# A change to a kernel

A Trainium2 kernel in Tile. Each change is traced through the code before it is run; then its result is given, and at the end why.

## The inputs

From the reference program:

~~~python
D_MODEL = 1024
BATCH = 1
SEQ = 512
DEPTH = 2
CHUNK = 64
Q_BLOCK = 128
PLE_DIM = 256
D_FF = 2816
CONV_DIM = 512
CONV_GROUPS = 8
CONV_K = 3
N_HEADS = 8
NOPE_DIM = 128
ROPE_DIM = 64
V_DIM = 128
Q_LORA = 384
KV_LORA = 256
ROPE_THETA = 10000.0
EPS = 1e-6
QK_DIM = NOPE_DIM + ROPE_DIM
ATTN_SCALE = QK_DIM ** -0.5
IN_SPLITS = (CONV_DIM, CONV_DIM, CONV_DIM, Q_LORA, KV_LORA, ROPE_DIM, D_MODEL, D_MODEL)
IN_COLS = sum(IN_SPLITS)
kernel_name = "hybrid_conv_mla_macaron_ple_trunk"
_drawn_inputs = setup_inputs
def setup_inputs(seed: int = 0) -> dict:
    key = jax.random.key(seed)
    ks = jax.random.split(key, 24)
    f32 = jnp.float32
    def w(k, shape, fan_in):
        return jax.random.normal(k, shape, f32) * (fan_in ** -0.5)
    def gain(k, shape):
        return 1.0 + 0.05 * jax.random.normal(k, shape, f32)
    x = jax.random.normal(ks[0], (BATCH, SEQ, D_MODEL), f32)
    p = jax.random.normal(ks[1], (DEPTH, BATCH, SEQ, PLE_DIM), f32)
    offset = jax.random.randint(ks[2], (BATCH, 1), 0, 4096, dtype=jnp.int32)
    positions = offset + jnp.arange(SEQ, dtype=jnp.int32)[None, :]
    return {
        "x": x,
        "p": p,
        "positions": positions,
        "ffn1_norm": gain(ks[3], (DEPTH, D_MODEL)),
        "ffn1_w_gu": w(ks[4], (DEPTH, D_MODEL, 2 * D_FF), D_MODEL),
        "ffn1_w_down": w(ks[5], (DEPTH, D_FF, D_MODEL), D_FF),
        "mix_norm": gain(ks[6], (DEPTH, D_MODEL)),
        "w_in": w(ks[7], (DEPTH, D_MODEL, IN_COLS), D_MODEL),
        "conv_w": w(ks[8], (DEPTH, CONV_K, CONV_DIM), CONV_K),
        "w_conv_out": w(ks[9], (DEPTH, CONV_DIM, D_MODEL), CONV_DIM),
        "q_norm": gain(ks[10], (DEPTH, Q_LORA)),
        "kv_norm": gain(ks[11], (DEPTH, KV_LORA)),
        "w_uq": w(ks[12], (DEPTH, Q_LORA, N_HEADS * QK_DIM), Q_LORA),
        "w_ukv": w(ks[13], (DEPTH, KV_LORA, N_HEADS * (NOPE_DIM + V_DIM)), KV_LORA),
        "w_mla_out": w(ks[14], (DEPTH, N_HEADS * V_DIM, D_MODEL), N_HEADS * V_DIM),
        "w_o": w(ks[15], (DEPTH, D_MODEL, D_MODEL), D_MODEL),
        "ffn2_norm": gain(ks[16], (DEPTH, D_MODEL)),
        "ffn2_w_gu": w(ks[17], (DEPTH, D_MODEL, 2 * D_FF), D_MODEL),
        "ffn2_w_down": w(ks[18], (DEPTH, D_FF, D_MODEL), D_FF),
        "ple_norm": gain(ks[19], (DEPTH, D_MODEL)),
        "w_ple_gate": w(ks[20], (DEPTH, D_MODEL, D_MODEL), D_MODEL),
        "w_ple_proj": w(ks[21], (DEPTH, PLE_DIM, D_MODEL), PLE_DIM),
        "final_norm": gain(ks[22], (D_MODEL,)),
    }
def setup_inputs(seed=0):
    import zlib
    import numpy as np
    out = dict(_drawn_inputs(seed))
    spreads = {}
    factors = {'q_norm': 8.0, 'kv_norm': 8.0, 'ple_norm': 5.139}
    for name, (base, spread) in spreads.items():
        noise = np.random.default_rng([zlib.crc32(name.encode()), seed]).standard_normal(out[name].shape)
        drawn = base * np.exp(spread * noise) if base else spread * noise
        out[name] = __import__('jax').numpy.asarray(drawn.astype(out[name].dtype))
    for name, factor in factors.items():
        out[name] = (out[name] * factor).astype(out[name].dtype)
    return out
~~~

## The kernel

This version passes the check below. Parts that the changes do not touch are left out, as marked.

~~~python
import math
from contextlib import ExitStack, nullcontext
import concourse.bass as bass
import concourse.tile as tile
from concourse import mybir
from concourse._compat import with_exitstack
from concourse.masks import make_identity
F32 = mybir.dt.float32
F32R = mybir.dt.float32r
I32 = mybir.dt.int32
AF = mybir.ActivationFunctionType
ALU = mybir.AluOpType
AX = mybir.AxisListType
P = 128
# ... lines 15 to 17 left out
ROPE = 64
VD = 128
EPS = 1e-6
# ... lines 21 to 27 stand in the diff
    def __init__(self, nc, src, sp, wp):
        self.nc, self.src, self.sp, self.wp = nc, src, sp, wp
        self.halves = []
        self.tiles = None
        self.ahead = []
    def buffer(self, name):
        return self.sp.tile([P, 1024], F32, tag="st", name=name)
    def raw(self, tiles, step=1024, between=(), first=None):
        i = len(self.halves)
        self.halves.append(tiles)
        st = self.buffer(f"st{i}")
# ... lines 39 to 43 left out
    def load_ahead(self, between, first=None):
        tiles = []
        self.ahead.append((tiles, self.raw(tiles, 512, between, first), 512))
    def split(self, src, step=1024):
        i = self.n_split = getattr(self, "n_split", -1) + 1
        hi = self.wp.tile([P, 1024], F32R, tag="wh", name=f"wh{i}")
        lo = self.wp.tile([P, 1024], F32R, tag="wl", name=f"wl{i}")
        for c in range(0, 1024, step):
            w = slice(c, c + step)
            if i == c == 0:
                self.nc.vector.tensor_copy(hi[:, w], src[:, w])
            else:
                self.nc.scalar.copy(hi[:, w], src[:, w])
            last = self.nc.vector.tensor_tensor(lo[:, w], src[:, w], hi[:, w].bitcast(F32), ALU.subtract)
        self.last_split = last.ins
        return hi, lo
    def close(self):
        self.tiles = None
    def fill(self):
        return 0 if self.tiles is None else len(self.tiles) % 8
# ... lines 64 to 67 left out
    def get(self, *tiles):
        c = self.fill()
        assert self.fits(len(tiles))
        if c == 0:
            if self.ahead:
                self.tiles, st, step = self.ahead.pop(0)
            else:
                self.tiles = []
                st, step = self.raw(self.tiles), 1024
            self.hi, self.lo = self.split(st, step)
        self.tiles += tiles
        w = slice(c * P, (c + len(tiles)) * P)
        return self.hi[:, w], self.lo[:, w]
# ... lines 81 to 86 left out
    def kept(self, tiles, buffer):
        res = []
        st = self.raw(tiles)
        for c in range(0, 1024, 512):
            hi, lo = buffer(f"kh{c}", F32R), buffer(f"kl{c}", F32R)
            self.nc.scalar.copy(hi, st[:, c:c + 512])
            self.nc.vector.tensor_tensor(lo, st[:, c:c + 512], hi.bitcast(F32), ALU.subtract)
            res.append((hi, lo))
        return res
    def wide(self, name, l, k, f):
        return [(name, l, k * P, f * 512 + i * P) for i in range(4)]
# ... lines 98 to 105 stand in the diff
        W = self.W
# ... lines 107 to 128 stand in the diff
    for i, tiles in enumerate(halves):
        for j, (name, l, r, c) in enumerate(tiles):
            a = arrays[name][l]
            cs = (c,) if isinstance(c, int) else c
# ... lines 133 to 137 left out
def trunk_kernel(ctx, tc, dims, x, p, positions, gains, rope_c, final_row, weights, out):
    nc = tc.nc
    S, D, DEPTH, PD, DFF, CONV, QL, KL = dims
    KD = D // P
    NT = S // P
    assert S == 512
    cp = ctx.enter_context(tc.tile_pool(name="cp", bufs=1))
    gp = ctx.enter_context(tc.tile_pool(name="gp", bufs=N_BIG))
    sp = ctx.enter_context(tc.tile_pool(name="sp", bufs=N_RAW))
# ... lines 147 to 162 stand in the diff
            return nc.vector.tensor_tensor(lo, src, hi.bitcast(F32), ALU.subtract)
        else:
            nc.scalar.activation(hi, src, AF.Copy, scale=scale)
            return nc.vector.scalar_tensor_tensor(lo, src, scale, hi.bitcast(F32), ALU.mult, ALU.subtract)
    def mm3(ps, w, v, first, last):
        (wh, wl), (vh, vl) = w, v
        nc.tensor.matmul(ps, wh, vh, start=first, stop=False)
        nc.tensor.matmul(ps, wh, vl, start=False, stop=False)
        nc.tensor.matmul(ps, wl, vh, start=False, stop=last)
    def proj(tiles, vs, name, ps=None):
        ps = PS(name) if ps is None else ps
        o = ps[:, :vs[0][0].shape[1]]
# ... lines 175 to 182 stand in the diff
                for ps, (wh, _) in zip(pss, ws):
                    nc.tensor.matmul(ps, wh, vh, start=True, stop=False)
                for ps, (_, wl) in zip(pss, ws):
                    nc.tensor.matmul(ps, wl, vh, start=False, stop=False)
                for ps, (wh, _) in zip(pss, ws):
                    nc.tensor.matmul(ps, wh, vl, start=False, stop=False)
                continue
            for ps, w in zip(pss, ws):
                mm3(ps, w, (vh, vl), k == 0, k == len(vs) - 1)
        return pss
    ones = cp.tile([P, P], F32R, tag="ones", name="ones")
# ... lines 194 to 204 left out
    for nm, layers, width in (("ffn1", DEPTH, D), ("mix", DEPTH, D), ("ffn2", DEPTH, D), ("ple", DEPTH, D),
                              ("q", DEPTH, QL), ("kv", DEPTH, KL), ("conv", 3 * DEPTH, CONV)):
# ... lines 207 to 210 left out
    def gain(nm, l, k):
        c = col_at[nm, l] + k
        return cols[:, c:c + 1]
    h = [cp.tile([P, S], F32, tag=f"h{k}", name=f"h{k}") for k in range(KD)]
    class Squares:
        def __init__(self, name):
            self.name, self.acc = name, None
        def add(self, t):
            w = t.shape[1]
            if self.acc is None:
                self.acc = G(self.name + "acc")[:, :w]
                nc.scalar.activation(self.acc, t, AF.Square)
                return
            sq = G(self.name + "sq")[:, :w]
            nc.scalar.activation(sq, t, AF.Square)
# ... lines 226 to 234 stand in the diff
        nc.scalar.activation(r, ps, AF.Abs_reciprocal_sqrt, scale=1.0 / n, bias=eps_t)
        nc.scalar.activation(t, r, AF.Square)
        nc.scalar.activation(ms, ps, AF.Identity, scale=1.0 / n, bias=eps_t)
# ... lines 238 to 251 stand in the diff
    warm = cp.tile([P, 1], F32, tag="warm", name="warm")
    nc.scalar.activation(warm, eps_t, AF.Copy)
    idle = PS("idle")
    for i in range(12):
        nc.tensor.matmul(idle[:, :P], ones.bitcast(F32), ones.bitcast(F32), start=True, stop=True)
    pt_w = [max(2, NT - j) * P for j in range(NT)]
    pt_z = [pt_w[j] - (NT - j) * P for j in range(NT)]
    def turned_tiles(name):
        out = []
        for p_ in "hl":
            t = [G(f"{name}pt{p_}{i}", F32R) for i in range(3)]
            t = [t[0], t[1][:, :pt_w[1]], t[2][:, :pt_w[2]], t[2][:, pt_w[2]:]]
            for j in range(NT):
                if pt_z[j]:
                    nc.vector.memset(t[j][:, :pt_z[j]].bitcast(F32), 0.0)
            out.append(t)
        return out
    cosT = cp.tile([P, S], F32, tag="cosT", name="cosT")
    sinT = cp.tile([P, S], F32, tag="sinT", name="sinT")
    def rotary():
# ... lines 272 to 287 left out
        for n_, c_ in ((big, c2[0] * 2 ** 15), (big, c2[1] * 2 ** 15), (sml, c2[0]), (big, c2[2] * 2 ** 15), (sml, c2[1]),
                       (big, c2[3] * 2 ** 15), (sml, c2[2]), (big, c2[4] * 2 ** 15), (sml, c2[3])):
# ... lines 290 to 298 left out
        nc.scalar.activation(sinT, ang, AF.Sin, scale=rc[:, 1:2])
    class Halved:
        def __init__(self, nm, l, name):
# ... lines 302 to 307 stand in the diff
        def own(self, j, xs, parts=False):
            H = S // 2
            left, right = slice(0, H), slice(H, S)
            x, t = G(f"{self.name}x{j}"), G(f"{self.name}t{j}")
            nc.scalar.mul(x, h[j], gain(self.nm, self.l, j))
            nc.vector.tensor_tensor(t[:, left], x[:, right], x[:, left], ALU.subtract)
# ... lines 314 to 320 stand in the diff
            H = S // 2
            left, right = slice(0, H), slice(H, S)
            k = j + KD // 2
            x, t, th, tl, parts = self.half.pop(j)
            y, u = G(f"{self.name}y{j}"), G(f"{self.name}u{j}")
            x_ins = nc.scalar.mul(y, h[k], gain(self.nm, self.l, k))
            nc.vector.tensor_tensor(t[:, right], y[:, right], x[:, right], ALU.subtract)
            nc.vector.tensor_tensor(u[:, left], t[:, right], x[:, left], ALU.add)
# ... lines 329 to 383 stand in the diff
        W.close()
        acts = {}
        ys = Halved(nm, l, name)
        n_whole = 4 if first else 0 if early > 2 else 2
        n0 = n_whole // 2
        def finish(n, f, c, src, t):
            i = 2 * n + f
            at = slice(c * H, (c + 1) * H)
            nc.vector.tensor_tensor(t, src, r[:, at].unsqueeze(1).to_broadcast([P, 2, H]), ALU.mult)
            nc.scalar.activation(t[:, 0, :], t[:, 0, :], AF.Silu)
            whole = i in acts
            if not whole:
                acts[i] = G(f"{name}an{i}")
            nc.vector.tensor_tensor(acts[i][:, at], t[:, 1, :], t[:, 0, :], ALU.mult)
# ... lines 398 to 404 stand in the diff
            if n_whole == 0:
                if j < 0:
                    ys.own(k, xs, True)
                elif j < early:
                    ys.other(j, xs)
                if k == KD - 2:
                    for n, j in ((0, 1), (0, 5), (1, 1)):
                        sevens.split(n, j)
# ... lines 413 to 444 stand in the diff
            ps = PS(f"{name}pd{f0}_{m}") if ps is None else ps
            for f in range(f0, f1):
                mm3(ps, W.get((nm + "_w_down", l, f * P, m * P)), acts[f], first_ and f == f0, last and f == f1 - 1)
            if last:
# ... lines 449 to 490 stand in the diff
            for o, i in ((a, a + 32), (a + 32, a)):
                nc.scalar.copy(t2[o:o + 32, :], src[i:i + 32, :])
        nc.vector.tensor_tensor(t1, src, cos, ALU.mult)
# ... lines 494 to 496 left out
    def mixer(l):
        name = f"m{l}"
        W.close()
        xs, acc = normed("mix", l, name)
        o_b, o_c, o_v = 0, CONV, 2 * CONV
        o_q = 3 * CONV
        o_kv = o_q + QL
        o_kr = o_kv + KL
# ... lines 505 to 511 stand in the diff
                t = G(f"{name}{nm}t{k}")
                nc.vector.tensor_tensor(t, ps, r, ALU.mult)
                ts.append(t)
                sq.add(t)
            return ts, sq.parts()
        def lat_norm(ts, acc, nm, scale=1.0):
            rl = rms(acc, len(ts) * P, name + nm, scale)
# ... lines 519 to 525 stand in the diff
            if k % 4 == 0:
                wa, wb = W.halves_of(*kr_cols[k:k + 4])
            t = slice(k % 4 * P, (k % 4 + 1) * P)
            nc.tensor.matmul(pkr, wa[:, t], vh, start=k == 0, stop=False)
# ... lines 530 to 537 left out
        qt = lat_scale(lat_in(o_q, QL, "q"), "q")
        kvt = lat_norm(*kvt, "kv")
        krt = rope(krn, cosT, sinT, name + "kr")
        ys = Halved("mix", l, name)
# ... lines 542 to 567 stand in the diff
            nc.vector.tensor_tensor(t, src, r[:, at].unsqueeze(1).to_broadcast([P, 2, S // 2]), ALU.mult)
            for w in range(2):
                i = 4 * n + 2 * f + w
                if gates[i] is None:
                    gates[i] = G(f"{name}g{i}")
                nc.scalar.activation(gates[i][:, at], t[:, w, :], AF.Sigmoid)
# ... lines 574 to 579 stand in the diff
                self.heads = (2 * pr, 2 * pr + 1)
                self.turned, self.q2, self.kn, self.qn, self.v = None, {}, {}, {}, None
            def q_rope(self):
                ps = proj(W.col("w_uq", l, tuple(hd * (NOPE + ROPE) + NOPE for hd in self.heads), QL), qc, self.n + "qr")
                self.turned = rope(ps, cosT, sinT, self.n + "qr")
# ... lines 585 to 598 left out
            def values(self):
                vs = []
# ... lines 601 to 612 left out
            def keys_queries(self, turned=None):
                last = W.pairs_fit(2, 10)
# ... lines 615 to 621 left out
                    if t == 0 and turned:
                        turned()
# ... lines 624 to 648 stand in the diff
            e = [G(f"{n}e{i}") for i in range(3)]
            e = [e[0][:, :P], e[1][:, :2 * P], e[0][:, P:], e[2]]
            sm = ep.tile([P, 16], F32, tag="sm", name=n + "sm")
            (qh, ql), (kh, kl), q2 = qk.qn[t], qk.kn[t], qk.q2[t]
            for i in range(NT):
                q = slice(i * P, (i + 1) * P)
                n_ = max(2, i + 1) * P
# ... lines 656 to 678 left out
        def mix_v(pr, t, qk):
            n = f"{name}o{pr}{t}"
            ps = PS(n + "av")
            for j in range(NT):
                vh, vl = qk.v[j // 2]
                c = (j % 2) * 256 + t * VD
                o = ps[:, S - pt_h[j].shape[1]:]
                nc.tensor.matmul(o, vh[:, c:c + VD], pt_h[j], start=j == 0, stop=False)
                nc.tensor.matmul(o, vh[:, c:c + VD], pt_l[j], start=False, stop=False)
                nc.tensor.matmul(o, vl[:, c:c + VD], pt_h[j], start=False, stop=j == NT - 1)
            return split(ps, n + "o")
        mla_cols = [W.col("w_mla_out", l, m * P, N_HEADS * VD) for m in range(KD)]
        mla_ps = []
        def mla_part(m, k0, k1):
            if k0 == 0:
                mla_ps.append(PS(f"{name}mop{m}"))
# ... lines 695 to 727 left out
        for m in range(KD):
            mla_part(m, N_HEADS - 2 if m < 3 else 0, N_HEADS)
            t = m_b[m]
# ... lines 731 to 736 stand in the diff
    def ple_parts(l, name):
        pt = []
        for k in range(PD // P):
            t = G(f"{name}pi{k}")
            nc.sync.dma_start(out=t, in_=p[l, k * P:(k + 1) * P, :])
            pt.append(split(t, f"{name}p{k}"))
        return pt
# ... lines 744 to 750 stand in the diff
            g = rp.tile([P, S], F32, tag="w", name=f"{name}g{m}")
            nc.vector.tensor_tensor(g, pg, r, ALU.mult)
            nc.scalar.activation(g, g, AF.Sigmoid)
# ... lines 754 to 760 stand in the diff
            if m == 1:
                r = rms(acc, D, name)
                add(0)
            if m >= 1:
                add(m)
    def rms_cols(ss, n, name, bias=None):
        fr = cp.tile([P, 16], F32, tag=name, name=name)
        ms, r, t = (fr[:, 4 * j:4 * j + n] for j in range(3))
        first = nc.scalar.activation(r, ss, AF.Abs_reciprocal_sqrt, scale=1.0 / D, bias=eps_t if bias is None else bias)
        nc.vector.tensor_scalar(ms, ss, 1.0 / D, EPS if bias is None else bias, ALU.mult, ALU.add)
        nc.vector.tensor_tensor(t, r, r, ALU.mult)
        nc.vector.scalar_tensor_tensor(t, t, -0.5, ms, ALU.mult, ALU.mult)
        nc.vector.scalar_tensor_tensor(r, t, 1.5, r, ALU.add, ALU.mult)
# ... lines 774 to 779 stand in the diff
        for f in range(NF):
            nc.sync.dma_start(out=rows[f], in_=final_row[:, f * 512:(f + 1) * 512].to_broadcast([P, 512]))
# ... lines 782 to 788 left out
        def all_tokens(w_name, f, vs, nm, after=None):
            pss = [PS(f"{name}{nm}{f}_{t}") for t in range(NT)]
# ... lines 791 to 813 left out
        sums = cp.tile([P, 4 * NT], F32, tag="sums", name="sums")
        done = {}
        def add(t, f, ps, at=slice(0, 512), part=None):
            g = G(f"{name}g{t}_{f}")[:, at]
            w = at.stop - at.start
            gate = nc.scalar.activation(g, ps[:, :w], AF.Sigmoid, scale=r[:, t:t + 1])
# ... lines 820 to 836 left out
        def scaled_by_act(t, f, rt, dma):
            nc.scalar.activation(hg[t], hg[t], AF.Copy, scale=rt)
# ... lines 839 to 845 stand in the diff
        kept, tiles = [], sum((W.wide("w_ple_gate", l, k, 1) for k in range(KD)), [])
        def between(k):
# ... lines 848 to 856 left out
        pss = all_tokens("w_ple_gate", 0, xs, "pg", between)
        r, _ = rms_cols(between.ss[:, :NT], NT, name + "r")
# ... lines 859 to 867 left out
        for t in range(NT):
            n = 2 if t == NT - 1 else 1
            H = 512 // n
            for i in range(n):
                at = slice(i * H, (i + 1) * H)
# ... lines 873 to 909 left out
def kernel(**inputs):
# ... lines 911 to 915 left out
    S, D = x.shape[1:]
    DEPTH, PD = ins["p"].shape[0], ins["p"].shape[3]
# ... lines 918 to 936 left out
    args = [nc.dram_tensor(n, a.shape, mybir.dt.from_np(a.dtype), kind="ExternalInput").ap()
            for n, a in arrays.items()]
    args.append(nc.dram_tensor("in_weights", (n_halves, P, 8 * P), F32, kind="ExternalInput").ap())
    out = nc.dram_tensor("out_0", (S, D), F32, kind="ExternalOutput").ap()
    with tile.TileContext(nc) as tc:
        halves = trunk_kernel(tc, dims, *args, out)
    assert sum(len(t) for t in halves) == n_tiles and len(halves) <= n_halves
# ... lines 944 to 946 left out
~~~

## The check

Each version is built for the chip and then run in the instruction-level simulator with its race detector on. The run must end, and the outputs must be finite and agree with the reference within bounds. A version can fail by a data race, a semaphore race, a deadlock, NaN or inf, wrong values, a read of memory that it has not written, or a refusal by the build. The simulator fills memory that was never written with NaN and refuses most reads of bytes that still belong to an earlier tile. Tile gives a tile its slot at its first write; tiles of one tag take their slots in the order in which the code first writes them, while other ready work may be reordered; a deadlock over slots is found when the kernel is built. The race detector takes semaphore waits and drains, with what follows from them, as order. Queue order serves between TensorE's matmuls and transposes, except in the row-tile case below; on another engine it does not order a compute instruction's write after an earlier compute instruction's read, whatever the distance. It also counts as data races, when nothing orders them, two engines on one PSUM bank and 32-partition quadrant, reads included; two matmuls from different row tiles of one tiling mode into one bank and quadrant; and two Pool instructions in which different Q7 cores both read or both write the same 16 partitions, the cores being counted from each operand's start partition. A wait on an engine's compute instruction covers its earlier compute instructions. Most reads of SBUF or PSUM bytes last written under another tensor's name are refused, padding included.

## Change 1, to the kernel above

~~~diff
--- before.py
+++ after.py
@@ -21,7 +21,8 @@
 ROPE_THETA = 10000.0
 SCALE = float((NOPE + ROPE) ** -0.5)
 TWO_PI_PARTS = (6.28125, 0.001922607421875, 1.2695789337158203e-05, 3.958120942115784e-09, 1.0231815394945443e-11)
-N_BIG = 60
+N_BIG = 36
+N_PAIR = 12
 N_RAW = 10
 N_WH = 4
 class Stream:
@@ -98,8 +99,8 @@
     def col(self, name, l, c, rows, r0=0):
         return [(name, l, r0 + k * P, c) for k in range(rows // P)]
 class Quad:
-    def __init__(self, W, quarters):
-        self.W = W
+    def __init__(self, W, quarters, early):
+        self.W, self.early = W, early
         for q in ("a11", "a21", "a22", "a12"):
             setattr(self, q, W.raw(quarters[q]))
     def part(self, j):
@@ -107,22 +108,34 @@
         tt = W.nc.vector.tensor_tensor
         if j == 1:
             return W.split(self.a11)
-        if j == 5:
-            self.s = W.buffer("s")
-            tt(self.s, self.a21, self.a22, ALU.add)
-            return W.split(self.s)
         if j == 2:
             return W.split(self.a12)
-        if j == 6:
-            tt(self.s, self.s, self.a11, ALU.subtract)
-            return W.split(self.s)
+        if j == 4:
+            return W.split(self.a22)
         if j == 3:
             tt(self.a12, self.a12, self.s, ALU.subtract)
             return W.split(self.a12)
-        if j == 7:
+        if self.early:
+            if j == 5:
+                self.s = W.buffer("s")
+                tt(self.s, self.a21, self.a22, ALU.add)
+                return W.split(self.s)
+            if j == 6:
+                tt(self.s, self.s, self.a11, ALU.subtract)
+                return W.split(self.s)
             tt(self.a11, self.a11, self.a21, ALU.subtract)
             return W.split(self.a11)
-        return W.split(self.a22)
+        if j == 6:
+            tt(self.a11, self.a11, self.a21, ALU.subtract)
+            self.s = W.buffer("s")
+            tt(self.s, self.a22, self.a11, ALU.subtract)
+            return W.split(self.s)
+        if j == 5:
+            tt(self.a21, self.a21, self.a22, ALU.add)
+            return W.split(self.a21)
+        return W.split(self.a11)
+class HiLo(tuple):
+    pair = None
 def pack(halves, n_halves, arrays):
     import numpy as np
     out = np.zeros((n_halves, P, 8, P), np.float32)
@@ -147,16 +160,48 @@
     wp = ctx.enter_context(tc.tile_pool(name="wp", bufs=N_WH))
     ep = ctx.enter_context(tc.tile_pool(name="ep", bufs=4))
     rp = ctx.enter_context(tc.tile_pool(name="rp", bufs=2))
-    mp = ctx.enter_context(tc.tile_pool(name="mp", bufs=8, space=bass.MemoryType.PSUM))
+    xp = ctx.enter_context(tc.tile_pool(name="xp", bufs=N_PAIR))
     W = Stream(nc, weights, sp, wp)
     def G(name, dt=F32):
         return gp.tile([P, S], dt, tag="g", name=name)
+    class Banks:
+        def __init__(self):
+            self.scope, self.n = None, 0
+        def close(self):
+            if self.scope is not None:
+                self.scope.close()
+            self.scope = ExitStack()
+            self.n += 1
+        def pool(self, name, bufs):
+            return self.scope.enter_context(tc.tile_pool(name=f"{name}{self.n}", bufs=bufs, space=bass.MemoryType.PSUM,
+                                                         reuse_waits="tile"))
+        def eight(self):
+            self.close()
+            self.single = self.pool("mp", 8)
+        def paired(self):
+            self.close()
+            self.chain, self.seeded, self.single = self.pool("bp", 2), self.pool("ap", 1), self.pool("mp", 2)
+    banks = Banks()
+    ctx.callback(lambda: banks.scope.close())
     def PS(name):
-        return mp.tile([P, 512], F32, tag="mm", name=name)
-    def split(src, name, scale=None):
-        hi, lo = G(name + "h", F32R), G(name + "l", F32R)
-        split_to(hi, lo, src, scale)
-        return hi, lo
+        return banks.single.tile([P, 512], F32, tag="mm", name=name)
+    def two(pool, name):
+        return pool.tile([P, 1024], F32, tag="bb", name=name).rearrange("p (w t) -> p w t", t=512)
+    def PB(name):
+        return two(banks.chain, name)
+    def PA(name):
+        return two(banks.seeded, name)
+    def halves(t):
+        return [t[:, 0, :], t[:, 1, :]]
+    def X(name):
+        t = xp.tile([P, 1024], F32R, tag="x", name=name).rearrange("p (a t) -> p a t", t=S)
+        v = HiLo((t[:, 0, :], t[:, 1, :]))
+        v.pair = t
+        return v
+    def split(src, name, scale=None, paired=False):
+        v = X(name) if paired else (G(name + "h", F32R), G(name + "l", F32R))
+        split_to(*v, src, scale)
+        return v
     def split_to(hi, lo, src, scale=None):
         if scale is None:
             nc.scalar.copy(hi, src)
@@ -175,8 +220,7 @@
         for k, (t, v) in enumerate(zip(tiles, vs)):
             mm3(o, W.get(t), v, k == 0, k == len(tiles) - 1)
         return ps
-    def projs(cols_, vs, names, part_by_part=False):
-        pss = [PS(n) for n in names]
+    def projs(cols_, vs, pss, part_by_part=False):
         for k, (vh, vl) in enumerate(vs):
             ws = [W.get(tiles[k]) for tiles in cols_]
             if k == 0 and part_by_part:
@@ -226,9 +270,9 @@
             nc.vector.tensor_tensor(self.acc, self.acc, sq, ALU.add)
         def parts(self):
             return split(self.acc, self.name + "a")
-    def rms(acc, n, name, scale=1.0):
+    def rms(acc, n, name, scale=1.0, ps=None):
         ah, al = acc
-        ps = PS(name + "ps")
+        ps = PS(name + "ps") if ps is None else ps
         nc.tensor.matmul(ps, ones, ah, start=True, stop=False)
         nc.tensor.matmul(ps, ones, al, start=False, stop=True)
         r, t, ms = (rp.tile([P, S], F32, tag=g, name=name + w) for g, w in (("r", "r"), ("w", "t"), ("w", "ms")))
@@ -238,14 +282,15 @@
         nc.vector.scalar_tensor_tensor(t, t, -0.5 * scale, ms, ALU.mult, ALU.mult)
         nc.vector.scalar_tensor_tensor(r, t, 1.5 * scale, r, ALU.add, ALU.mult)
         return r
-    def normed(nm, l, name, after=None):
+    def normed(nm, l, name, after=None, paired=True):
         xs, sq = [], Squares(name)
         for k in range(KD):
-            xs.append(split(h[k], f"{name}x{k}", gain(nm, l, k)))
+            xs.append(split(h[k], f"{name}x{k}", gain(nm, l, k), paired))
             sq.add(h[k])
             if after:
                 after(k, xs)
         return xs, sq.parts()
+    banks.paired()
     x_loads = [dict(out=h[k], in_=x[k * P:(k + 1) * P, :]) for k in range(KD)]
     for k in range(0, KD, 2):
         W.load_ahead(((x_loads[k],), (x_loads[k + 1],)), nc.scalar if k == 0 else None)
@@ -302,6 +347,9 @@
             self.nm, self.l, self.name = nm, l, name
             self.ys = {p_: [] for p_ in range(1, 8)}
             self.half = {}
+        @staticmethod
+        def both(v, at):
+            return v[0][:, at], v.pair[:, :, at]
         def row(self, j, xs):
             self.own(j, xs)
             self.other(j, xs)
@@ -314,7 +362,7 @@
             th, tl = G(f"{self.name}t{j}h", F32R), G(f"{self.name}t{j}l", F32R)
             if parts:
                 split_to(th[:, left], tl[:, left], t[:, left])
-            self.ys[1].append(tuple(v[:, left] for v in xs[j]))
+            self.ys[1].append(self.both(xs[j], left))
             self.ys[5].append((th[:, left], tl[:, left]))
             self.half[j] = x, t, th, tl, parts
         def other(self, j, xs):
@@ -329,55 +377,103 @@
             nc.vector.tensor_tensor(u[:, right], y[:, left], u[:, left], ALU.subtract)
             at = right if parts else slice(0, S)
             split_to(th[:, at], tl[:, at], t[:, at])
-            uh, ul = G(f"{self.name}u{j}h", F32R), G(f"{self.name}u{j}l", F32R)
-            last = split_to(uh, ul, u)
-            for p_, v, at in ((2, xs[k], left), (3, xs[k], right), (7, (th, tl), right), (6, (uh, ul), left), (4, (uh, ul), right)):
-                self.ys[p_].append(tuple(w[:, at] for w in v))
+            us = X(f"{self.name}us{j}")
+            last = split_to(*us, u)
+            self.ys[7].append((th[:, right], tl[:, right]))
+            for p_, v, at in ((2, xs[k], left), (3, xs[k], right), (6, us, left), (4, us, right)):
+                self.ys[p_].append(self.both(v, at))
             return x_ins.ins, last.ins
     class Sevens:
         H = S // 2
-        BANK = {1: "b", 6: "b", 7: "b", 4: "b", 5: "c", 3: "c", 2: "a"}
-        def __init__(self, w, l, name, ys, columns, done):
-            self.w, self.l, self.name, self.ys, self.columns, self.done = w, l, name, ys, columns, done
+        def __init__(self, w, l, name, ys, columns, done, early=0):
+            self.w, self.l, self.name, self.ys, self.columns, self.done, self.early = w, l, name, ys, columns, done, early
             self.todo = {}
         def quad(self, n):
-            cs = self.columns(n)
-            quarters = {f"a{a_ + 1}{b_ + 1}": [(self.w, self.l, (4 * b_ + k) * P, c) for k in range(4) for c in cs[a_]]
-                        for a_ in range(2) for b_ in range(2)}
-            return {"w": Quad(W, quarters)}
+            if n not in self.todo:
+                cs = self.columns(n)
+                quarters = {f"a{a_ + 1}{b_ + 1}": [(self.w, self.l, (4 * b_ + k) * P, c) for k in range(4) for c in cs[a_]]
+                            for a_ in range(2) for b_ in range(2)}
+                self.todo[n] = {"w": Quad(W, quarters, n < self.early)}
+            return self.todo[n]
         def split(self, n, j):
-            if n not in self.todo:
-                self.todo[n] = self.quad(n)
-            self.todo[n]["part", j] = self.todo[n]["w"].part(j)
-        def product(self, ps, d, j):
+            d = self.quad(n)
+            d["part", j] = d["w"].part(j)
+        def tile(self, n, what):
+            return G(f"{self.name}{n}{what}").rearrange("p (w t) -> p w t", t=self.H)
+        def joint(self, ps, d, j):
             hi, lo = d.pop(("part", j), None) or d["w"].part(j)
-            for k, (vh, vl) in enumerate(self.ys[j]):
+            for k, (vh, pair) in enumerate(self.ys[j]):
+                for w in range(2):
+                    at = slice((2 * k + w) * P, (2 * k + w + 1) * P)
+                    nc.tensor.matmul(ps[:, w, :].rearrange("p (a t) -> p a t", t=self.H), hi[:, at], pair, start=j == 1 and k == 0,
+                                     stop=False, skip_group_check=True)
+                    nc.tensor.matmul(ps[:, w, :self.H], lo[:, at], vh, start=False, stop=k == 3, skip_group_check=True)
+        def product(self, ps, d, j, start=False):
+            hi, lo = d.pop(("part", j), None) or d["w"].part(j)
+            for k, v in enumerate(self.ys[j]):
+                vh, vl = v if j in (5, 7) else (v[0], v[1][:, 1, :])
                 for w in range(2):
                     at = slice((2 * k + w) * P, (2 * k + w + 1) * P)
                     for i, (a_, b_) in enumerate(((hi, vh), (hi, vl), (lo, vh))):
-                        nc.tensor.matmul(ps[:, w, :], a_[:, at], b_, start=j in (1, 5, 2) and w + k + i == 0,
-                                         stop=w + k + i == 6, skip_group_check=True)
+                        nc.tensor.matmul(ps[:, w, :], a_[:, at], b_, start=start and w + k + i == 0,
+                                         stop=k == 3 and i == 2, skip_group_check=True)
+        def seed(self, n, what):
+            d = self.todo[n]
+            d[what] = PA(f"{self.name}{n}{what}")
+            nc.scalar.copy(d[what].rearrange("p w t -> p (w t)"), d["b"].rearrange("p w t -> p (w t)"))
+        def out(self, n, ps, f, c):
+            t = self.tile(n, f"o{f}{c}")
+            nc.scalar.copy(t, ps[:, :, self.H:])
+            nc.vector.tensor_tensor(t, ps[:, :, :self.H], t, ALU.add)
+            self.done(n, f, c, t, t)
         def step(self, n, j):
-            if n not in self.todo:
-                self.todo[n] = self.quad(n)
-            d = self.todo[n]
-            nn = f"{self.name}{n}"
-            def T(what):
-                return G(nn + what).rearrange("p (w t) -> p w t", t=self.H)
-            bank = self.BANK[j]
-            if j in (1, 5, 2):
-                d[bank] = PS(nn + bank).rearrange("p (w t) -> p w t", t=self.H)
-            ps = d[bank]
-            self.product(ps, d, j)
-            if j in (1, 5, 6):
-                d[j] = T(f"c{j}")
-                nc.scalar.copy(d[j], ps)
-            elif j == 4:
-                self.done(n, 1, 0, ps, T("t"))
+            d, H, early = self.quad(n), self.H, n < self.early
+            tt = nc.vector.tensor_tensor
+            if j == 1:
+                d["b"] = PB(f"{self.name}{n}b")
+                self.joint(d["b"], d, j)
+                if not (early and n):
+                    self.seed(n, "a")
+            elif j == 2:
+                self.joint(d["a"], d, j)
+                self.out(n, d.pop("a"), 0, 0)
+                if n + 1 < self.early:
+                    self.seed(n + 1, "a")
+            elif j == 6:
+                self.joint(d["b"], d, j)
+                if early:
+                    d["u"] = [self.tile(n, f"u{w}") for w in range(2)]
+                    for w in range(2):
+                        nc.scalar.copy(d["u"][w], d["b"][:, :, w * H:(w + 1) * H])
+                    tt(d["c5"], d["c5"], d["u"][1], ALU.add)
+                else:
+                    self.seed(n, "d")
+            elif j == 5:
+                d["c5"] = self.tile(n, "c5")
+                if early:
+                    d["c"] = PS(f"{self.name}{n}c").rearrange("p (w t) -> p w t", t=H)
+                    self.product(d["c"], d, j, True)
+                    nc.scalar.copy(d["c5"], d["c"])
+                else:
+                    self.product(d["d"][:, :, H:], d, j)
+                    nc.scalar.copy(d["c5"], d["d"][:, :, H:])
+            elif j == 7:
+                self.product(d["b"][:, :, :H], d, j)
+                t = d.pop("c5")
+                tt(t, d["b"][:, :, :H], t, ALU.add)
+                self.done(n, 1, 1, t, t)
+            elif j == 3 and early:
+                self.product(d["c"], d, j)
+                t, l = d.pop("u")
+                tt(t, t, l, ALU.add)
+                tt(t, d.pop("c"), t, ALU.add)
+                self.done(n, 0, 1, t, t)
+            elif j == 3:
+                self.joint(d["d"], d, j)
+                self.out(n, d.pop("d"), 0, 1)
             else:
-                i, f, c = {2: (1, 0, 0), 3: (6, 0, 1), 7: (5, 1, 1)}[j]
-                nc.vector.tensor_tensor(d[i], ps, d[i], ALU.add)
-                self.done(n, f, c, d[i], d[i])
+                self.joint(d["b"], d, j)
+                self.out(n, d.pop("b"), 1, 0)
     def ffn(l, nm, name, first=False, beside=None, early=2):
         H = S // 2
         nf = DFF // P
@@ -398,7 +494,7 @@
             if whole:
                 acts[i] = split(acts[i], f"{name}a{i}")
         sevens = Sevens(nm + "_w_gu", l, name, ys.ys, lambda n: [[c + (2 * n + a_) * P for c in (0, DFF)] for a_ in range(2)],
-                        finish)
+                        finish, 0 if n_whole else 2)
         step = sevens.step
         def early_rows(k, xs):
             j = k - KD // 2
@@ -413,32 +509,13 @@
             elif 0 <= j < early:
                 ys.row(j, xs)
         xs, acc = normed(nm, l, name, early_rows)
-        if n_whole == 0:
-            x_ins, sums = ys.other(KD // 2 - 1, xs)
-            with tc.issue_after(x_ins):
-                step(0, 1)
-                step(0, 5)
-            r = rms(acc, D, name)
-            with tc.issue_after(x_ins):
-                step(1, 1)
-                step(1, 5)
-            order = (2, 6, 3)
-        else:
-            cs = [[W.col(nm + "_w_gu", l, c + f * P, D) for c in (0, DFF)] for f in range(n_whole)]
-            names = [[f"{name}p{w}{f}" for w in "gu"] for f in range(n_whole)]
-            n = 2 if first else 1
-            pss = projs(sum(cs[:n], []), xs, sum(names[:n], []), first)
-            r = rms(acc, D, name)
-            for f in range(n, n_whole):
-                pss += projs(cs[f], xs, names[f])
-            for j in range(early, KD // 2):
-                ys.row(j, xs)
-            order = (1, 2, 5, 6, 3)
+        pss, pds = {}, {}
         def activate(f):
             g, u = G(f"{name}gn{f}"), G(f"{name}un{f}")
-            nc.vector.tensor_tensor(g, pss[2 * f], r, ALU.mult)
+            pg, pu = pss.pop(f)
+            nc.vector.tensor_tensor(g, pg, r, ALU.mult)
             nc.scalar.activation(g, g, AF.Silu)
-            nc.vector.tensor_tensor(u, pss[2 * f + 1], r, ALU.mult)
+            nc.vector.tensor_tensor(u, pu, r, ALU.mult)
             nc.vector.tensor_tensor(u, u, g, ALU.mult)
             acts[f] = split(u, f"{name}a{f}")
         def down(m, f0, f1, ps=None, last=True, first_=True):
@@ -449,42 +526,83 @@
                 nc.vector.scalar_tensor_tensor(h[m], ps, 0.5, h[m], ALU.mult, ALU.add)
             return ps
         np_ = nf // 2
-        behind = sums if n_whole == 0 else None
-        for f in range(n_whole - 2):
+        f_last = (np_ - 3) // 2 * 4
+        downs = []
+        def fill():
+            if downs:
+                m, f0 = downs.pop(0)
+                down(m, f0, f0 + 4)
+        def next_quad(n):
+            for i, j in enumerate((1, None, 4, 2, None, 6, None, 5, 7, 3, None)):
+                if j is None:
+                    if i < 10 or downs and downs[0][1] < f_last:
+                        fill()
+                    continue
+                step(n if j == 4 else n + 1, j)
+                if j == 4 and n % 2:
+                    downs.extend((m, 2 * n - 2) for m in range(KD))
+        if n_whole == 0:
+            x_ins, sums = ys.other(KD // 2 - 1, xs)
+            with tc.issue_after(x_ins):
+                step(0, 1)
+                step(0, 5)
+            r = rms(acc, D, name)
+            with tc.issue_after(x_ins):
+                step(1, 1)
+                step(1, 5)
+            behind = sums
+            for n, j in ((0, 2), (0, 6), (0, 3), (0, 7), (1, 2), (0, 4), (1, 6), (1, 3), (1, 7)):
+                with tc.issue_after(behind):
+                    step(n, j)
+                behind = W.last_split
+            n0 = 1
+        else:
+            cs = [[W.col(nm + "_w_gu", l, c + f * P, D) for c in (0, DFF)] for f in range(n_whole)]
+            def whole(f):
+                return halves(PB(f"{name}p{f}"))
+            if first:
+                pss[0], pss[1] = whole(0), whole(1)
+                projs(cs[0] + cs[1], xs, pss[0] + pss[1], True)
+            else:
+                pss[0] = whole(0)
+                projs(cs[0], xs, pss[0])
+            r = rms(acc, D, name, ps=halves(PA(name + "ps"))[0])
+            if first:
+                activate(0)
+                pss[2] = [PS(f"{name}p{w}2") for w in "gu"]
+                projs(cs[2], xs, pss[2])
+                activate(1)
+            for j in range(early, KD // 2):
+                ys.row(j, xs)
+            activate(n_whole - 2)
+            f = n_whole - 1
+            step(n0, 1)
+            pss[f] = [proj(cs[f][0], xs, f"{name}pg{f}")]
+            step(n0, 2)
+            step(n0, 6)
+            pss[f].append(proj(cs[f][1], xs, f"{name}pu{f}"))
+            step(n0, 5)
             activate(f)
-        with tc.issue_after(sums) if n_whole == 0 else nullcontext():
-            for j in order:
-                if n_whole and j in (2, 6):
-                    activate(n_whole - (2 if j == 2 else 1))
-                step(n0, j)
-        for n in range(n0, np_):
-            f0 = (n - 2) // 2 * 4
-            if n == np_ - 1:
-                pds = []
-                for i, j in enumerate((7, 4, None)):
-                    pds.append(down(i, f0, f0 + 4, last=False))
-                    if j:
-                        step(n, j)
-                if beside:
-                    beside()
-                for m in range(KD):
-                    if m < 3:
-                        down(m, f0 + 4, nf, pds[m], first_=False)
-                    else:
-                        down(m, f0, nf)
-                break
-            between = [(lambda m=m, f0=f0: down(m, f0, f0 + 4)) for m in range(4 * (n % 2), 4 * (n % 2) + 4)] if n > 1 else []
-            for i, (n_, j_) in enumerate(((n + 1, 1), (n, 7), (n + 1, 5), (n, 4), (n + 1, 2), (n + 1, 6), (n + 1, 3))):
-                if n_whole == 0 and n < 2:
-                    if (n_, j_) not in ((1, 1), (1, 5)):
-                        with tc.issue_after(behind):
-                            step(n_, j_)
-                        if n == 0 and j_ != 3:
-                            behind = W.last_split
-                else:
-                    step(n_, j_)
-                if i in (1, 2, 3, 5) and between:
-                    between.pop(0)()
+            step(n0, 7)
+            step(n0, 3)
+            if first:
+                downs.extend((m, 0) for m in range(KD))
+        for n in range(n0, np_ - 1):
+            next_quad(n)
+        f0 = f_last
+        left = [m for m in range(KD) if (m, f0) in downs]
+        assert len(left) == len(downs)
+        for m in left[:3]:
+            pds[m] = down(m, f0, f0 + 4, PA(f"{name}pd{m}")[:, 0, :] if len(pds) == 2 else None, last=False)
+            if len(pds) == 1:
+                step(np_ - 1, 4)
+        if beside:
+            beside()
+        for m in range(KD):
+            if m in left[3:]:
+                down(m, f0, nf)
+            else:
+                down(m, f0 + 4, nf, pds.get(m), first_=m not in pds)
     def rope(src, cos, sin, name):
         t1, t2 = G(name + "t1"), G(name + "t2")
         for a in range(0, P, 64):
@@ -505,7 +623,8 @@
         o_gc = o_kr + ROPE
         o_gm = o_gc + D
         def lat_in(c0, width, nm):
-            return [proj(W.col("w_in", l, c0 + k * P, D), xs, f"{name}{nm}p{k}") for k in range(width // P)]
+            pss = halves(PB(f"{name}{nm}p")) + [PS(f"{name}{nm}p2")]
+            return [proj(W.col("w_in", l, c0 + k * P, D), xs, None, pss[k]) for k in range(width // P)]
         def lat_scale(pss, nm):
             ts, sq = [], Squares(name + nm)
             for k, ps in enumerate(pss):
@@ -519,7 +638,8 @@
             for k, t in enumerate(ts):
                 nc.vector.scalar_tensor_tensor(t, t, gain(nm, l, k), rl, ALU.mult, ALU.mult)
             return ts
-        pkv = projs([W.col("w_in", l, o_kv + k * P, D) for k in range(KL // P)], xs, [f"{name}kvp{k}" for k in range(KL // P)])
+        pkv = halves(PB(name + "kvp"))
+        projs([W.col("w_in", l, o_kv + k * P, D) for k in range(KL // P)], xs, pkv)
         pkr = PS(name + "krp")
         kr_cols = W.col("w_in", l, (o_kr, o_kr), D)
         for k, (vh, vl) in enumerate(xs):
@@ -542,26 +662,6 @@
         yc = []
         r2 = G(name + "r2")
         nc.vector.tensor_tensor(r2, r, r, ALU.mult)
-        for k in range(CONV // P):
-            ps = proj(W.col("w_in", l, o_c + k * P, D), xs, f"{name}Cp{k}")
-            c = G(f"{name}c{k}")
-            nc.vector.tensor_tensor(c, ps, r2, ALU.mult)
-            ps = proj(W.col("w_in", l, o_v + k * P, D), xs, f"{name}Vp{k}")
-            z = G(f"{name}z{k}")
-            nc.vector.tensor_tensor(z, ps, c, ALU.mult)
-            y = G(f"{name}y{k}")
-            cw = [gain("conv", l * 3 + j, k) for j in range(3)]
-            nc.scalar.mul(y, z, cw[2])
-            nc.vector.scalar_tensor_tensor(y[:, 1:], z[:, :-1], cw[1], y[:, 1:], ALU.mult, ALU.add)
-            nc.vector.scalar_tensor_tensor(y[:, 2:], z[:, :-2], cw[0], y[:, 2:], ALU.mult, ALU.add)
-            ps = proj(W.col("w_in", l, o_b + k * P, D), xs, f"{name}Bp{k}")
-            b = G(f"{name}b{k}")
-            nc.vector.tensor_tensor(b, ps, r, ALU.mult)
-            nc.vector.tensor_tensor(y, y, b, ALU.mult)
-            yc.append(split(y, f"{name}yc{k}"))
-            ys.row(k, xs)
-            if k == 1:
-                qt = lat_norm(*qt, "q", SCALE)
         gates = [None] * (2 * KD)
         def gate(n, f, c, src, t):
             at = slice(c * (S // 2), (c + 1) * (S // 2))
@@ -574,6 +674,38 @@
         def conv_out(m):
             ps = proj(W.col("w_conv_out", l, m * P, CONV), yc, f"{name}cop{m}")
             nc.vector.tensor_tensor(gates[m], ps, gates[m], ALU.mult)
+        step = Sevens("w_in", l, name + "g", ys.ys,
+                      lambda n: [[o_gc + (4 * n + 2 * a_ + w) * P for w in range(2)] for a_ in range(2)], gate).step
+        for k in range(CONV // P):
+            last = k == CONV // P - 1
+            ps = proj(W.col("w_in", l, o_c + k * P, D), xs, f"{name}Cp{k}")
+            c = G(f"{name}c{k}")
+            nc.vector.tensor_tensor(c, ps, r2, ALU.mult)
+            if last:
+                ys.row(k, xs)
+                step(0, 1)
+            ps = proj(W.col("w_in", l, o_v + k * P, D), xs, f"{name}Vp{k}")
+            z = G(f"{name}z{k}")
+            nc.vector.tensor_tensor(z, ps, c, ALU.mult)
+            y = G(f"{name}y{k}")
+            cw = [gain("conv", l * 3 + j, k) for j in range(3)]
+            nc.scalar.mul(y, z, cw[2])
+            nc.vector.scalar_tensor_tensor(y[:, 1:], z[:, :-1], cw[1], y[:, 1:], ALU.mult, ALU.add)
+            nc.vector.scalar_tensor_tensor(y[:, 2:], z[:, :-2], cw[0], y[:, 2:], ALU.mult, ALU.add)
+            if last:
+                step(0, 2)
+                step(0, 6)
+            ps = proj(W.col("w_in", l, o_b + k * P, D), xs, f"{name}Bp{k}")
+            b = G(f"{name}b{k}")
+            nc.vector.tensor_tensor(b, ps, r, ALU.mult)
+            nc.vector.tensor_tensor(y, y, b, ALU.mult)
+            yc.append(split(y, f"{name}yc{k}"))
+            if not last:
+                ys.row(k, xs)
+            if k == 1:
+                qt = lat_norm(*qt, "q", SCALE)
+        for j in (5, 7, 3):
+            step(0, j)
         class Pair:
             def __init__(self, pr):
                 self.n = f"{name}h{pr}"
@@ -624,25 +756,25 @@
                 if last:
                     self.value_weights()
         pairs = [Pair(pr) for pr in range(N_HEADS // 2)]
-        step = Sevens("w_in", l, name + "g", ys.ys,
-                      lambda n: [[o_gc + (4 * n + 2 * a_ + w) * P for w in range(2)] for a_ in range(2)], gate).step
-        for j in (1, 2, 5, 6, 3):
-            step(0, j)
         n_last = KD // 2 - 1
+        outs = list(range(KD - 1))
+        def conv_outs(n):
+            for m in outs[:n]:
+                conv_out(m)
+            del outs[:n]
         for n in range(n_last):
-            between = [(lambda m=m: conv_out(m)) for m in range(4 * n - 4, min(4 * n, KD - 1))] if n else []
-            order = [(n + 1, 1), (n, 7), (n + 1, 5), (n, 4)]
-            order += [(n + 1, j) for j in ((6, 2, 7, 3, 4) if n + 1 == n_last else (2, 6, 3))]
-            for i, (n_, j_) in enumerate(order):
+            for n_, j_, n_out in ((n + 1, 1, n > 0), (n, 4, 0), (n + 1, 2, 0), (n + 1, 6, 1), (n + 1, 5, 0), (n + 1, 7, 0),
+                                  (n + 1, 3, 1)):
                 step(n_, j_)
-                if i in (1, 2, 3, 4 if n + 1 == n_last else 5) and between:
-                    between.pop(0)()
-                if (n_, j_) == (n_last, 7):
+                conv_outs(n_out)
+                if (n_, j_) == (n_last, 6):
                     qc = [split(t, f"{name}qn{k}") for k, t in enumerate(qt)]
                     kvc = [split(t, f"{name}kvn{k}") for k, t in enumerate(kvt)]
                     krh, krl = split(krt, name + "kr")
-                if (n_, j_) == (n_last, 3):
-                    pairs[0].q_rope()
+        conv_outs(len(outs))
+        pairs[0].q_rope()
+        step(n_last, 4)
+        banks.eight()
         m_a, m_b = gates[:KD], gates[KD:]
         def scores(pr, t, qk):
             n = f"{name}s{pr}{t}"
@@ -731,6 +863,7 @@
             nc.vector.tensor_tensor(t, mla_ps[m], t, ALU.mult)
             nc.vector.tensor_tensor(t, t, m_a[m], ALU.add)
             merged.append(split(t, f"{name}mg{m}"))
+        banks.paired()
         for m in range(KD):
             ps = proj(W.col("w_o", l, m * P, D), merged, f"{name}wop{m}")
             nc.vector.tensor_tensor(h[m], ps, h[m], ALU.add)
@@ -744,7 +877,7 @@
     def ple(l):
         name = f"e{l}"
         pt = ple_parts(l, name)
-        xs, acc = normed("ple", l, name)
+        xs, acc = normed("ple", l, name, paired=False)
         pss = []
         def add(m):
             pg, pp = pss[m]
@@ -754,7 +887,7 @@
             nc.vector.tensor_tensor(g, pp, g, ALU.mult)
             nc.vector.tensor_tensor(h[m], h[m], g, ALU.add)
         for m in range(KD):
-            pg, pp = PS(f"{name}gp{m}"), PS(f"{name}pp{m}")
+            pg, pp = halves((PA if m % 3 == 2 else PB)(f"{name}gp{m}"))
             proj(W.col("w_ple_gate", l, m * P, D), xs, None, pg)
             proj(W.col("w_ple_proj", l, m * P, PD), pt, None, pp)
             pss.append((pg, pp))
@@ -774,6 +907,7 @@
         return r, first.ins
     def ple_last(l):
         name = f"e{l}"
+        banks.eight()
         pt = ple_parts(l, name)
         NF = D // 512
         rows = [G(f"fg{f}") for f in range(NF)]
@@ -839,7 +973,7 @@
             store(t, f, hg[t], dma)
         xs, sq = [], Squares(name)
         for k in range(KD):
-            xs.append(split(h[k], f"{name}x{k}", gain("ple", l, k)))
+            xs.append(split(h[k], f"{name}x{k}", gain("ple", l, k), True))
         ins = [inputs(0)]
         for k in range(KD):
             sq.add(h[k])
~~~

### Trace

1. The hunks in order.
 - `N_BIG = 36` (was 60), new `N_PAIR = 12`. `Quad` takes `early` and reorders the in-place weight sums. New class `HiLo`.
 - PSUM pools move into `Banks` (`eight`, or `paired` with `bp` 2, `ap` 1, `mp` 2). New pool `xp`, with `X` and `split(..., paired)`.
 - `projs` takes its PSUM tiles, `rms` takes `ps`, `normed` takes `paired`.
 - `Halved` gives joint operands; its u tiles move to `X`.
 - `Sevens` gains `joint`, `seed`, `out` and early and late orders.
 - ffn gets a new order with `downs` and `next_quad`.
 - The mixer uses PB for q and kv latents, interleaves the conv and gate steps, and calls `banks.eight()` before scores and `banks.paired()` before `w_o`.
 - `ple` and `ple_last` choose pools.

2. Space. `gp` falls from 60 × 2 KiB = 120 KiB to 72 KiB. `xp` adds 12 × 4 KiB = 48 KiB. The sum is unchanged. PSUM `paired` is 2×2 + 1×2 + 2 = 8 banks and `eight` is 8 banks. Both fit the eight banks of the Trainium skill's PSUM page.

3. `Quad` algebra. Late order is 1, 2, 6, 5, 7, 3, 4. Step 6 makes a11 − a21, then s = a22 − a11 + a21, equal to the old s. Step 5 changes a21 only after that. Step 3 reads s after step 6. The early branch keeps the old order 5, then 6. The parts agree.

4. `joint`. `pair[:, :, at]` is [P, 2, 256], so 512 columns into one bank: hi·vh on the left, hi·vl on the right, then lo·vh on the left. `out` adds the halves through one SBUF copy, so only one PSUM tensor input reaches VectorE. In the late order `c5` takes d's right half (right of 1+6, plus 5). Step 7 adds b's left half, giving 1+6+5+7. Step 3 leaves 1+6+5+3 in d, and step 4 leaves 1+6+7+4 in b. The values close.

5. Does the seed survive? `nc.scalar.copy(d[what]...)` does not set written-bits, and the following matmuls have `start=False`. In the first ffn, `rms(..., ps=halves(PA(name + "ps"))[0])` sets bank 0 of the `ap` slot. Bank 1 has no printed matmul before the first seed. The Trainium skill's PSUM page says the bits are all set after initialisation on silicon, in which case the seed is added to. The simulator's starting state is not printed, so this stays a possible wrong value.

6. ffn PSUM slots. For `first`, `downs` starts with 8 entries. n=2 leaves 4, n=3 leaves 8, and so on; n=9 leaves 8, all with f0=16, so the assertion holds. With `n0 = 1`, n=9 leaves 6 (m = 2..7). `pds` takes two PS tiles and, when `len(pds) == 2`, a PA tile. Then `down(0, 20, nf)` wants a third PS while m=2 and m=3 hold both. The matmuls that finish m=2 open no new PSUM tile and may be taken ahead, so a slot can come free. No certain cycle here.

7. `X` slots. `normed` takes 8 and `us` takes 4 in each ffn and mixer phase, against 12. This closes at the limit: a later phase waits only for the previous one.

8. `gp` slots late in the mixer. These still come from tag `"g"`: `gates` 16, since `gates[i] = G(f"{name}g{i}")`; `yc` 4 splits = 8; `qc` 3 splits = 6; `kvc` 2 splits = 4; `krh, krl` 2. `split` without `paired` uses `G`. Together that is 16 + 8 + 12 = 36, the whole pool, before any temporary. At (3, 7), 14 gates + 8 + 12 = 34, `c5` makes 35, gate 14 makes 36, and gate 15 wants a 37th while `c5` is still its source. Could `yc` leave earlier? `outs = list(range(KD - 1))` leaves m=7 for a later call in lines not printed, so an early release through reordering is not wholly excluded. The suspicion is followed into attention, where `yc` may be taken as gone.

9. `gp` slots in attention. All 16 gates stay live: `m_a, m_b = gates[:KD], gates[KD:]` are read in the closing loop, by `tensor_tensor(t, mla_ps[m], t, ALU.mult)` with `t = m_b[m]` and by the add of `m_a[m]`. That loop also needs every head's output.
 - `qc` (6) must last to the last pair: `q_rope` calls `proj(..., qc, ...)` for each pair. `kvc` (4) and `kr` (2) likewise serve keys and values; their readers are partly left out.
 - Counting only gates and `qc` gives 22. With `kvc` and `kr` it is 28, leaving 8 of 36.

10. What one head needs beside that. `scores` opens `e = [G(f"{n}e{i}") for i in range(3)]`: 3 slots. `turned_tiles` opens `G(f"{name}pt{p_}{i}", F32R) for i in range(3)` for both "h" and "l": 6 slots. The operands `qk.qn[t], qk.kn[t]` are hi/lo pairs, and `q2` and `qk.v[j // 2]` (two hi/lo pairs) must be live too. `mix_v` then returns `split(ps, n + "o")`, 2 more.
 - While `mix_v` runs: pt 6, v 4, output 2 = 12 above the 28, so 40 > 36.
 - At the scores: kn and qn 4, e 3, and v or pt soon after.
 - Before the change the pool had 60, and the slots of `xs` and u (16 + 8) came back to tag `"g"` once the gate steps ended. 28 + 12 plus the next head's operands fitted. Now those 24 slots sit in `xp`, tag `"x"`, which attention never opens: no printed attention line passes `paired=True` or calls `X`.

11. Can reordering help? Running a later pair's projections early frees `qc` or `kvc` only by opening more `"g"` tiles for their results. The gates wait for all heads. Releasing `yc` is already assumed. So the write that needs the 37th slot waits for releases that lie behind it in the same tag's order. The destination pools of v, kn and qn are in left-out lines; if they are in `gp`, as the printed helpers suggest, the cycle is fixed by the counts.

12. The PSUM switch itself. At `banks.eight()` the old tiles are released after their readers, and `reuse_waits="tile"` suggests per-tile waits; nothing printed breaks this.

13. Weighing. The algebra, bank counts and stream order close. The seed on bank 1 is possible trouble only at run time. The `gp` shortage comes first because slots are settled at build: 36 persistent tiles at the end of the gates, then a head's working set on top of 28. The forecast is a slot deadlock found by the build.

Verdict before the run: it deadlocks (chance of passing: 22 in 100).

### Result

The version deadlocked.

~~~text
DeadlockException: Deadlock detected!
Tile m0g15_4921 (needed by I-4922, InstActivation from kernel.py::673) is waiting for a slot of tag 'g' of pool 'gp' (bufs=36); all of that tag's slots are held by m0g0_4039, m0g10_4639, m0g11_4641, m0g12_4785, m0g13_4787, m0g14_4919, m0g1_4041, m0g2_4167, m0g3_4169, m0g3c5_4858, m0g4_4279, m0g5_4281, m0g6_4389, m0g7_4391, m0g8_4535, m0g9_4537, m0krh_4854, m0krl_4855, m0kvn0h_4846, m0kvn0l_4847, m0kvn1h_4850, m0kvn1l_4851, m0qn0h_4834, m0qn0l_4835, m0qn1h_4838, m0qn1l_4839, m0qn2h_4842, m0qn2l_4843, m0yc0h_3612, m0yc0l_3613, m0yc1h_3737, m0yc1l_3738, m0yc2h_3876, m0yc2l_3877, m0yc3h_4102, m0yc [cut]
Tile wh146_5267 (needed by I-5269, InstTensorCopy from kernel.py::57) is waiting for a slot of tag 'wh' of pool 'wp' (bufs=4); all of that tag's slots are held by wh138_4817, wh143_5015, wh144_5066, wh145_5124.
Tile st117_6352 (needed by I-6353, InstDMACopy from kernel.py::41) is waiting for a slot of tag 'st' of pool 'sp' (bufs=10); all of that tag's slots are held by st107_5265, st108_5331, st109_5557, st110_5613, st111_5849, st112_5921, st113_6148, st114_6236, st115_6272, st116_6315.
If the tiles on a line above must be live at the same time, raise bufs= for their tag or give some of them another tag.
  line 1075, in kernel: with tile.TileContext(nc) as tc:
~~~

## Trying a fix

Step 8 found this fault. `m0g15_4921` waits at (3, 7) behind gates 0 to 14, `m0g3c5_4858`, the q, kv and kr splits and the `yc` names, before the message is cut. Long-lived latent and head pairs need tag `x`, which stands free in attention.

~~~diff
--- before.py
+++ after.py
@@ -769,7 +769,7 @@
                 conv_outs(n_out)
                 if (n_, j_) == (n_last, 6):
-                    qc = [split(t, f"{name}qn{k}") for k, t in enumerate(qt)]
-                    kvc = [split(t, f"{name}kvn{k}") for k, t in enumerate(kvt)]
-                    krh, krl = split(krt, name + "kr")
+                    qc = [split(t, f"{name}qn{k}", paired=True) for k, t in enumerate(qt)]
+                    kvc = [split(t, f"{name}kvn{k}", paired=True) for k, t in enumerate(kvt)]
+                    krh, krl = split(krt, name + "kr", paired=True)
         conv_outs(len(outs))
         pairs[0].q_rope()
@@ -819,5 +819,5 @@
                 nc.tensor.matmul(o, vh[:, c:c + VD], pt_l[j], start=False, stop=False)
                 nc.tensor.matmul(o, vl[:, c:c + VD], pt_h[j], start=False, stop=j == NT - 1)
-            return split(ps, n + "o")
+            return split(ps, n + "o", paired=True)
         mla_cols = [W.col("w_mla_out", l, m * P, N_HEADS * VD) for m in range(KD)]
         mla_ps = []
~~~

The latents take six `x` slots: four come back after (3, 1), the others after (3, 3), and neither step needs them. Six head outputs fill the twelve; the last two likely take slots of spent `qc`. Tag `g` then holds 16 gates and 8 `yc` tiles, leaving 12 until the left-out last `conv_out`. SBUF totals do not change. A second shortage at the first head is the main risk, since its working set is partly left out. Chance of passing: 42 in 100.

The patched version stopped with an error in the simulator.

~~~text
RuntimeError: I-555: start=False matmul into a02a_516 where no matmul of this kernel has set or cleared has_written, so whether it accumulates depends on what an earlier kernel left behind; that is only well-defined onto zeroed PSUM (memset it first, or use start=True)
~~~

### A second try, on top of the first

The slot fault is gone: the build ends, and a fault that it hid now shows, the one of step 5. `a02a_516` is the tile of `seed(2, "a")` in the first ffn. `nc.scalar.copy` fills its two banks without touching `has_written`, and `joint` then adds with start=False. Before it, `rms` on `halves(PA(name + "ps"))[0]` set the bits of bank 0 of `ap` alone, so bank 1 is untouched. The same slip stands behind every `banks.paired()`: the eight single tiles share the physical banks, and `mix_v` and likely `scores` write them, some at less than 512 columns, where start=True clears the rest. A repair can set all 512 columns of both `ap` banks whenever that pool opens. `paired` serves both openings; later printed start=True users of `PA` write whole banks.

~~~diff
--- before.py
+++ after.py
@@ -182,4 +182,9 @@
             self.close()
             self.chain, self.seeded, self.single = self.pool("bp", 2), self.pool("ap", 1), self.pool("mp", 2)
+            t = PA(f"bits{self.n}")
+            for w in range(2):
+                for c in range(4):
+                    nc.tensor.matmul(t[:, w, c * P:(c + 1) * P], ones.bitcast(F32), ones.bitcast(F32), start=c == 0, stop=True,
+                                     skip_group_check=True)
     banks = Banks()
     ctx.callback(lambda: banks.scope.close())
~~~

In each bank the first matmul clears the bits and the four together set all 512 columns on 128 partitions. Scalar writes leave them set, so every seed is added to. The operands are those of the `idle` matmuls, and the tile is released unread as `idle` is. No slot or byte is added. The risk left is another run-time fault behind this one, or a numeric bound; the products were retraced and close. Chance of passing: 77 in 100.

The patched version passed the check.

The run confirms that the build ends and that the outputs agree with the reference; the patched version was not run on a chip. The patch cures the fault: it sets the bits that the seeds need, at the cost of eight small matmuls at each opening of `ap`. Nothing of the change is taken back. The try is wrong to give `mix_v` as a cause at the second opening of `ap`: its only `start=True` matmul is that of `j == 0`, where `pt_h[0]` is 512 columns wide, so it clears no bit that it does not set again. Only left-out matmuls, such as those of `scores`, could leave bits clear, so that "the same slip stands behind every `banks.paired()`" is likely at most. The move of the head outputs was not tested alone. No further printed place needs mending.

## Why change 1 failed

The message gives the first rule: a tile needs a free slot of its tag at its first write. `c5` cannot go before gate 15, because the `w = 1` Sigmoid reads it and writes that gate. The other holders are read later in the mixer. `N_BIG = 60` protected these gate lines before.

The second rule is the Trainium skill's, on its PSUM page: only TensorE instructions change `has_written`, and a matmul without `first_mm` adds only where the bit is set. A seed copied by ScalarE is therefore kept only where the bit is set in each quadrant and column. The kernel can count on that only if a matmul of its own set the bit; otherwise it rests on what was left before the kernel ran, and that is what the simulator refused. Before the change no accumulation started from a copied value: `start=j in (1, 5, 2)` opened each bank with a matmul of its own, and `idle` had to prepare nothing.

On a chip. The build stops while the instructions are being ordered, so no program exists and nothing reaches a chip.

The trace in hindsight. Step 8 decided the first stop: "gate 15 wants a 37th while `c5` is still its source" is the wait itself. Steps 9 to 11 and 13 then moved the stop into attention. Step 13's "then a head's working set on top of 28" is false as the place of the stop. Step 9's count assumed `yc` gone, while the first message lists it as held. Steps 10 and 11 rested partly on left-out lines for the pools of v, kn and qn; their shortage was not run alone, and the patched version moved both the latents and the head outputs to `xp`.

Step 5 held the second fault. Its "Bank 1 has no printed matmul before the first seed" is what the run met, though the simulator refused the matmul instead of giving a wrong value. Step 12 looked only at the waits for the old tiles. It did not ask which bits the banks carry when `paired` opens again, and waits do not restore cleared bits. Whether any were clear there rests on left-out matmuls, so its "nothing printed breaks this" is not shown to be false.

To carry over. When a change shrinks a shared tag, count its live tiles at the write where a step opens its last results while their source is still unread, and stop at the first write that exceeds the slots and before which no holder can be released, reordering included. When it seeds PSUM from another engine with values other than zero, find the matmuls of the kernel that set the bits of every seeded column and quadrant, and see that no later `start=True` matmul in the same bank left any of them clear.
